# A change to a kernel

A Trainium2 kernel in Tile. Each change is traced through the code before it is run; then its result is given, and at the end why.

## The inputs

From the reference program:

~~~python
D_MODEL = 2048
BATCH = 1
SEQ = 256
DEPTH = 1
HEAD_DIM = 128
N_HEADS = D_MODEL // HEAD_DIM
N_KV_HEADS = 4
ROPE_DIM = HEAD_DIM // 4
ROPE_THETA = 500000.0
N_IDX_HEADS = 16
IDX_DIM = 64
IDX_ROPE_DIM = IDX_DIM // 4
TOPK_MAX = 256
Q_BLOCK = 128
D_RNN = (4 * D_MODEL // 3) // 256 * 256
LRU_BLOCKS = 16
LRU_BLOCK = D_RNN // LRU_BLOCKS
CONV_WIDTH = 4
LRU_C = 8.0
D_FF = (8 * D_MODEL // 3 + 255) // 256 * 256
LN_EPS = 1e-5
DN_ALPHA = (2.0 * DEPTH) ** 0.25
DN_BETA = (8.0 * DEPTH) ** -0.25
IN_WIDTHS = (N_HEADS * HEAD_DIM, N_KV_HEADS * HEAD_DIM, N_KV_HEADS * HEAD_DIM,
             N_IDX_HEADS * IDX_DIM, IDX_DIM, N_IDX_HEADS, D_RNN, D_RNN, 2 * D_MODEL)
IN_TOTAL = sum(IN_WIDTHS)
kernel_name = "hybrid_dsa_rglru_macaron_deepnorm"
_drawn_inputs = setup_inputs
def setup_inputs(seed: int = 0) -> dict:
    key = jax.random.key(seed)
    ks = jax.random.split(key, 24)
    f32 = jnp.float32
    L = DEPTH
    def nrm(k, shape, fan_in, mult=1.0):
        return jax.random.normal(k, shape, f32) * (fan_in ** -0.5) * mult
    def gain(k):
        return 1.0 + 0.02 * jax.random.normal(k, (L, D_MODEL), f32)
    def bias(k, n):
        return 0.02 * jax.random.normal(k, (L, n), f32)
    u = jax.random.uniform(ks[13], (L, D_RNN), f32, minval=0.9, maxval=0.999)
    s = u ** (1.0 / LRU_C)
    lru_lambda = jnp.log(s) - jnp.log1p(-s)
    return {
        "x": jax.random.normal(ks[0], (BATCH, SEQ, D_MODEL), f32),
        "positions": jnp.tile(jnp.arange(SEQ, dtype=jnp.int32)[None, :], (BATCH, 1)),
        "ffn1_w_in": nrm(ks[1], (L, D_MODEL, 2 * D_FF), D_MODEL),
        "ffn1_w_out": nrm(ks[2], (L, D_FF, D_MODEL), D_FF, DN_BETA),
        "ln1_g": gain(ks[3]),
        "ln1_b": bias(ks[4], D_MODEL),
        "w_in": nrm(ks[5], (L, D_MODEL, IN_TOTAL), D_MODEL),
        "conv_w": nrm(ks[6], (L, CONV_WIDTH, D_RNN), CONV_WIDTH),
        "conv_b": bias(ks[7], D_RNN),
        "lru_wa": nrm(ks[8], (L, LRU_BLOCKS, LRU_BLOCK, LRU_BLOCK), LRU_BLOCK),
        "lru_ba": bias(ks[9], D_RNN),
        "lru_wx": nrm(ks[10], (L, LRU_BLOCKS, LRU_BLOCK, LRU_BLOCK), LRU_BLOCK),
        "lru_bx": bias(ks[11], D_RNN),
        "lru_lambda": lru_lambda,
        "w_attn_branch": nrm(ks[12], (L, N_HEADS * HEAD_DIM, D_MODEL), N_HEADS * HEAD_DIM),
        "w_rnn_branch": nrm(ks[14], (L, D_RNN, D_MODEL), D_RNN),
        "w_out": nrm(ks[15], (L, D_MODEL, D_MODEL), D_MODEL, DN_BETA),
        "ln2_g": gain(ks[16]),
        "ln2_b": bias(ks[17], D_MODEL),
        "ffn2_w_in": nrm(ks[18], (L, D_MODEL, 2 * D_FF), D_MODEL),
        "ffn2_w_out": nrm(ks[19], (L, D_FF, D_MODEL), D_FF, DN_BETA),
        "ln3_g": gain(ks[20]),
        "ln3_b": bias(ks[21], D_MODEL),
    }
def setup_inputs(seed=0):
    import zlib
    import numpy as np
    out = dict(_drawn_inputs(seed))
    spreads = {}
    factors = {'ln1_g': 2.724,
     'conv_b': 4.052,
     'lru_ba': 45.345,
     'lru_bx': 34.224,
     'ln2_g': 2.877,
     'ln2_b': 2.797,
     'ln3_g': 8.268,
     'ln3_b': 7.957}
    for name, (base, spread) in spreads.items():
        noise = np.random.default_rng([zlib.crc32(name.encode()), seed]).standard_normal(out[name].shape)
        drawn = base * np.exp(spread * noise) if base else spread * noise
        out[name] = __import__('jax').numpy.asarray(drawn.astype(out[name].dtype))
    for name, factor in factors.items():
        out[name] = (out[name] * factor).astype(out[name].dtype)
    return out
~~~

## The kernel

This version passes the check below. Parts that the changes do not touch are left out, as marked.

~~~python
from collections import deque
from contextlib import ExitStack, nullcontext
import concourse.bass as bass
import concourse.tile as tile
from concourse import mybir
from concourse._compat import with_exitstack
F32 = mybir.dt.float32
F32R = mybir.dt.float32r
I32 = mybir.dt.int32
AF = mybir.ActivationFunctionType
OP = mybir.AluOpType
AX = mybir.AxisListType.X
P = 128
S = 256
D = 2048
FF = 5632
NK = D // P
NKF = FF // P
NBK = NKF // 2
SEGS = ((0, 2), (2, 6), (6, 10), (10, 14), (14, 18), (18, 22))
NH = 16
NKV = 4
NIH = 16
RNN = 2560
NR = RNN // P
EPS = 1e-5
ALPHA = 2.0 ** 0.25
THETA = 500000.0
TOPK = 64
NEG = -1e30
TAKEN = -3e38
ATT_SCALE = 128.0 ** -0.5
WI_SCALE = 16.0 ** -0.5 * 64.0 ** -0.5
LRU_C = 8.0
GRP = 4
TPG = NR // GRP
COLS = {}
# ... lines 38 to 42 left out
NCOLS = _n
LAG = 2
U_BUFS = 53
Z_BUFS = 1
T_BUFS = 8
RAW_BUFS = 5
RAWF_BUFS = 3
WS_BUFS = 1
HL_BUFS = 5
AHEAD = 4
LOADS = 6
FORMS = ("p1q3", "p2", "q5p7", "q4p6")
PIECE = 1024
THREE = (1, 2, 3)
BANKS = {"c": (0, 1), "p1q3": (2, 0), "p2": (0,), "q5p7": (3,), "q4p6": (1, 2)}
FAST_A = (2, 3)
ONE_A = (3,)
# ... lines 60 to 81 left out
def layer_plans():
    plans = [block_plan((), 0)] * 2
    plans += [block_plan((1, 3), 2, 0)] + [block_plan(THREE if n == 4 else (1, 3), 2, 0) for n in (3, 4, 5)]
    plans += [block_plan(THREE, 4, 3)] * (NBK - 6)
    return plans
FILLS = [(g, nb, 2 * p) for g, (b0, b1) in enumerate(SEGS[:-1]) for nb in range(4) for p in range(b1 - b0)]
PLANS = layer_plans()
A_ORDER = (6, 7, None, 4, 5, 0, 1, 2, 3)
A_FAST = {b: () if b == 6 else ONE_A if b in (5, 1) else FAST_A for b in range(8)}
GATE_FAST = ((), (), (), (3,), FAST_A, FAST_A, (), ())
YA_FAST = ((), (0, 1), (0, 1), (0, 1))
YR_FAST = ((0, 1), (0, 1), (0,), (0,))
MG_FAST = ((), (0, 1), (0, 1))
YA_FORMS = (0, 1)
YR_FORMS = (0, 1)
MG_FORMS = (0, 1)
LAG_MG = (7, 4)
assert sum(f == "o" for p in PLANS for f, _ in p) == len(FILLS)
OUT_LAST = ([(nb, k) for nb in (0, 1) for k in (0, 2, 4)] + [(nb, 6) for nb in (0, 1)]
            + [(nb, k) for nb in (2, 3) for k in (0, 2, 4, 6)])
LAG_T = (7, 6)
LAG_LN = 3
WIDE = 2
WARM = 10
LAG_ROPE = 6
def pairs(w):
    return w.rearrange("p (h q) -> p q h", h=2)
class Weights:
# ... lines 110 to 122 left out
    def key(self, i):
        ap, form = self.pieces[i]
        return id(ap) if form else i
    def size(self, i):
        ap, form = self.pieces[i]
        return ap.shape[1] if not form else 512 if form == "p2" else PIECE
    def load_to(self, i, between=None):
        nc = self.nc
        while self.loaded <= min(i, len(self.pieces) - 1):
            ap, form = self.pieces[self.loaded]
            k = self.key(self.loaded)
            if k not in self.raw:
                n = ap.shape[1]
                if form:
                    t = self.fast_pool.tile([P, 2 * PIECE], F32, name=f"rf{self.loaded}", tag="rf", bufs=RAWF_BUFS)
                else:
                    t = self.pool.tile([P, PIECE], F32, name=f"raw{self.loaded}", tag="raw", bufs=RAW_BUFS)
# ... lines 140 to 142 left out
                if self.loaded:
                    nc.sync.dma_start(t[:, :n], ap)
                else:
                    nc.sync.dma_start(t[:, :n // 2], ap[:, :n // 2])
                    nc.sync.dma_start(t[:, n // 2:n], ap[:, n // 2:])
            self.loaded += 1
    def prefetch(self, n):
        nc = self.nc
        done = self.loaded
        for i in range(self.loaded, len(self.pieces)):
            ap, form = self.pieces[i]
            if form and self.key(i) not in self.raw:
                self.loaded, n = i, n - 1
                self.load_to(i)
                if not n:
                    break
        self.loaded = done
    def operand(self, k, form):
        v = self.nc.vector
        b = self.raw[k].rearrange("p (r j c) -> p j r c", r=4, j=4)
        if form == "p1q3":
            t = self.fast_pool.tile([P, PIECE], F32, name=f"ws{self.split}", tag="ws", bufs=WS_BUFS)
# ... lines 165 to 176 left out
    def split_to(self, i, step=PIECE):
        nc = self.nc
        while self.split <= min(i, len(self.pieces) - 1):
# ... lines 180 to 192 left out
            h, l = (self.pool.tile([P, PIECE], F32R, name=f"w{s}{self.split}", tag=f"w{s}", bufs=HL_BUFS)
# ... lines 194 to 228 left out
    def __init__(self):
        self.lanes = {}
    def add(self, lane, gen, width=1):
        self.lanes.setdefault(lane, [deque(), [], width])[0].append(gen)
    def step(self):
        for lane in list(self.lanes):
            queue, active, width = self.lanes[lane]
            for g in list(active):
                if next(g, StopIteration) is StopIteration:
                    active.remove(g)
            if len(active) < width and queue:
                g = queue.popleft()
                if next(g, StopIteration) is not StopIteration:
                    active.append(g)
    def busy(self, lane):
        return lane in self.lanes and bool(self.lanes[lane][0] or self.lanes[lane][1])
    def drain(self, *lanes):
        while any(self.busy(l) for l in lanes):
            self.step()
class Lazy:
    def __init__(self, n, per, make, ahead=1):
        self.n, self.per, self.make, self.ahead = n, per, make, ahead
        self.tiles = []
        self.made = 0
        self.halves = None
    def __len__(self):
        return self.n
    def __getitem__(self, k):
        while self.made < min(self.n // self.per, k // self.per + 1 + self.ahead):
            self.tiles += self.make(self.made)
            self.made += 1
        return self.tiles[k]
@with_exitstack
def tile_layer(ctx, tc, x_fm, x_tm, pos, f1a, f1o, wA, wki, wB, wG, lru, wab, wrb, wo, f2a, f2o,
               cols_d, ln1_g, ln1_b, ln2_g, ln2_b, ln3_g, ln3_b, out):
    nc = tc.nc
    pool = ctx.enter_context(tc.tile_pool(name="sb", bufs=1))
    spill = ctx.enter_context(tc.tile_pool(name="dr", bufs=1, space=bass.MemoryType.DRAM))
    psum = ctx.enter_context(tc.tile_pool(name="ps", bufs=1, space=bass.MemoryType.PSUM))
    ctx.enter_context(tc.manual_schedule(engines={mybir.EngineType.PE, mybir.EngineType.SP, mybir.EngineType.Pool}))
    V, A, T, G = nc.vector, nc.scalar, nc.tensor, nc.gpsimd
    count = [0]
    def name(s):
        count[0] += 1
        return f"{s}{count[0]}"
    def U(s="u", dt=F32):
        return pool.tile([P, 512], dt, name=name(s), tag="u", bufs=U_BUFS)
    def UHL(s):
        return U(s, F32R).rearrange("p (a t) -> p a t", a=2)
    def T1(s="t"):
        return temps.tile([P, S], F32, name=name(s), tag="t", bufs=T_BUFS)
    def SM(n, s="s", dt=F32):
        return pool.tile([P, 32], dt, name=name(s), tag="sm", bufs=21)[:, :n]
    def C(shape, s, dt=F32):
        return pool.tile(shape, dt, name=s)
    def MM():
        return psum.tile([P, 512], F32, name=name("mm"), tag="mm", bufs=4)
    def BP():
        return psum.tile([P, 512], F32, name=name("bp"), tag="bp", bufs=4)
    bg = Background()
    pieces = []
    def plain(aps):
        for ap in aps:
            for o in range(0, ap.shape[1], PIECE):
                pieces.append((ap[:, o:min(ap.shape[1], o + PIECE)], None))
# ... lines 294 to 306 left out
    def ffn_pieces(fa, fo):
        fills = iter(FILLS)
        for n, plan in enumerate(PLANS):
            block_pieces(fa[n], plan, fills, fo)
        for nb, k in OUT_LAST:
            k += 2 * SEGS[-1][0]
            plain([fo[nb][:, k * 512:k * 512 + PIECE]])
# ... lines 314 to 321 left out
    RX, RG = 0, NR
# ... lines 323 to 342 left out
    W = Weights(nc, pool, pieces, bg.step)
    W.wide = lambda: U("wd", F32R)
    W.fast_pool = ctx.enter_context(tc.tile_pool(name="f1", bufs=1))
    temps = ctx.enter_context(tc.tile_pool(name="t", bufs=1))
    xraw = [U("x") for _ in range(NK // 2)]
    def warm_up():
        raw, t = U("wu"), U("wu", F32R)
        V.memset(raw, 1.0)
        V.tensor_copy(t, raw)
        for _ in range(WARM):
            ps = BP()
            T.matmul(ps, t[:, :P], t, start=True, stop=True)
    warm_up()
    def load_x_fm(k2):
        nc.sync.dma_start(xraw[k2], x_fm[:, k2 * 512:(k2 + 1) * 512])
    def split_x(k2):
        r = []
        for c in range(2):
            src = xraw[k2][:, c * S:(c + 1) * S]
            hl = UHL("xs")
            A.activation(hl[:, 0], src, AF.Copy)
            V.tensor_tensor(hl[:, 1], src, hl[:, 0], op=OP.subtract)
            r.append(hl)
        return r
# ... lines 367 to 382 left out
    def col(k, i):
        o, w = COLS[k]
        return cols[:, o + i:o + i + 1]
# ... lines 386 to 393 left out
    def first_consts():
        V.tensor_scalar(ident, jp, 0.0, None, op0=OP.is_equal)
        yield
    def consts():
        V.tensor_scalar(tri, jp, 0.0, NEG, op0=OP.is_gt, op1=OP.mult)
# ... lines 399 to 419 left out
    def recurrent_consts():
# ... lines 421 to 432 left out
        V.tensor_tensor(ya, lam, n, op=OP.max)
        yield
        V.tensor_scalar(ya, ya, 86.0, None, op0=OP.min)
        V.tensor_scalar(n, ya, 1.4426950408889634, 12582912.0, op0=OP.mult, op1=OP.add)
        V.tensor_scalar(n, n, 12582912.0, None, op0=OP.subtract)
        yield
        r = SM(NR)
        V.scalar_tensor_tensor(r, n, 0.693359375, ya, op0=OP.mult, op1=OP.subtract)
# ... lines 441 to 448 left out
        b = SM(NR)
        bi = SM(NR, dt=I32)
        V.tensor_scalar(b, n, -8388608.0, 127.0 * 8388608.0, op0=OP.mult, op1=OP.add)
        V.tensor_copy(bi, b)
        V.tensor_tensor(e, e, bi.bitcast(F32), op=OP.mult)
# ... lines 454 to 456 left out
        V.tensor_scalar(z, e, 2.0, None, op0=OP.add)
        V.reciprocal(z, z)
        V.tensor_tensor(z, z, e, op=OP.mult)
        yield
        V.tensor_tensor(z2, z, z, op=OP.mult)
# ... lines 462 to 468 left out
        V.tensor_tensor(q, q, z, op=OP.mult)
        V.scalar_tensor_tensor(q, q, 2.0, y, op0=OP.mult, op1=OP.add)
# ... lines 471 to 479 left out
    def later(gen, ins):
        while True:
            with tc.issue_after(ins):
                if next(gen, StopIteration) is StopIteration:
                    return
            yield
    def left(src, forms, k):
        s = U("sf")
        a = [v.rearrange("p (t c) -> p t c", t=2) for v in src]
        q = s.rearrange("p (f c) -> p f c", f=4)
        V.tensor_tensor(q[:, 0], a[0][:, 1], a[1][:, 1], op=OP.subtract)
        V.tensor_tensor(q[:, 2], a[0][:, 0], a[0][:, 1], op=OP.subtract)
        V.tensor_tensor(q[:, 1], q[:, 0], a[0][:, 0], op=OP.subtract)
        V.tensor_tensor(q[:, 3], a[1][:, 0], q[:, 1], op=OP.add)
        h, l = U("sh", F32R), U("sl", F32R)
        A.activation(h, s, AF.Copy)
        V.tensor_tensor(l, s, h, op=OP.subtract)
        forms[k] = h, l
    def left_x(forms):
        for q in THREE:
            for k in (2 * q, 2 * q + 1):
                left((xraw[k][:, :S], xraw[k][:, S:]), forms, k)
                yield
    def left_later(src, forms, k):
        yield
        left(src, forms, k)
    def left_again(x, forms, chunks):
        for k in (2 * q + r for q in chunks for r in range(2)):
            f = [T1(), T1()]
            for c in range(2):
                V.tensor_tensor(f[c], x[2 * k + c][:, 0], x[2 * k + c][:, 1], op=OP.add)
            yield
            left(f, forms, k)
            yield
# ... lines 514 to 517 left out
    Y = [[None] * 4 for _ in range(2)]
    def load_x():
        for _ in range(4):
            yield
        for nb in range(4):
            for t in range(2):
                Y[t][nb] = U("y")
                nc.sync.dma_start(Y[t][nb], x_tm[t * P:(t + 1) * P, nb * 512:(nb + 1) * 512])
            yield
        for nb in range(4):
            for t in range(2):
                A.activation(Y[t][nb], Y[t][nb], AF.Copy, scale=ALPHA)
                yield
    bg.add("y", load_x())
    def row(v, nb, s):
        t = U(s)
        G.dma_start(t, bass.AP(tensor=v.tensor, offset=v.offset + nb * 512, ap=[[0, P], [1, 512]]))
        return t
    def residual(g, b, away=None):
        for nb in range(4):
            gr, br = row(g, nb, "gr"), row(b, nb, "br")
            if away:
                for t in range(2):
                    Y[t][nb] = U("y")
                    G.dma_start(Y[t][nb], away[t][nb])
            yield
            for t in range(2):
                y = Y[t][nb]
                V.scalar_tensor_tensor(y, y, ALPHA, gr, op0=OP.mult, op1=OP.mult)
                yield
                V.scalar_tensor_tensor(y, br, ALPHA, y, op0=OP.mult, op1=OP.add)
                yield
    def mmB(ps, x, w, first, last):
        T.matmul(ps, w[0], x.rearrange("p a t -> p (a t)"), start=first, stop=False)
        T.matmul(ps[:, :S], w[1], x[:, 0], start=False, stop=last)
    def blockB(x):
        ps = MM()
        for k in range(len(x)):
            mmB(ps, x[k], W.unit(P), k == 0, k == len(x) - 1)
        return ps
    def three(ps, xh, xl, w, start, stop):
        ps = ps.rearrange("p (q h) -> p q h", h=2)
        T.matmul(ps, xh, w[0], start=start, stop=False)
        T.matmul(ps, xh, w[1], start=False, stop=False)
        T.matmul(ps, xl, w[0], start=False, stop=stop)
    def halves_of(x, t):
        return x[:, 0, t * P:(t + 1) * P], x[:, 1, t * P:(t + 1) * P]
    def tokens(ps, x, t, w, start, stop):
        three(ps, *halves_of(x, t), w, start, stop)
    def together(ops):
        ops = [(ps.rearrange("p (q h) -> p q h", h=2), *rest) for ps, *rest in ops]
        for ps, xh, xl, w, start, stop in ops:
            T.matmul(ps, xh, w[0], start=start, stop=False)
            T.matmul(ps, xl, w[0], start=False, stop=False)
        for ps, xh, xl, w, start, stop in ops:
            T.matmul(ps, xh, w[1], start=False, stop=stop)
# ... lines 574 to 618 left out
            def xop(i, t):
                return [tuple(x[4 * k + 2 * r + i][:, a, t * P:(t + 1) * P] for a in range(2)) for r in range(2)]
            def sop(i):
                return [tuple(v[:, i * P:(i + 1) * P] for v in fs[r]) for r in range(2)]
            def run(ps, ops, start, stop):
                return [(ps, *ops[r], W.unit(S), start and r == 0, stop and r == 1) for r in range(2)]
# ... lines 625 to 636 left out
        def half(t, k, w):
            tokens(ps[t], x[k], t, w, k == 0, k == n - 1)
# ... lines 639 to 658 left out
    def sumB(ps):
        t = T1()
        A.activation(t, ps[:, S:], AF.Copy)
        s = T1()
        V.tensor_tensor(s, ps[:, :S], t, op=OP.add)
        return s
    def split(dst, f):
        A.activation(dst[:, 0], f, AF.Copy)
        V.tensor_tensor(dst[:, 1], f, dst[:, 0], op=OP.subtract)
    stats = {}
    def new_stats(widths=(24, 24)):
        stats["st"] = [SM(30, "st")[:, :n] for n in widths]
    def y_add(ps, nb, t):
        y = Y[t][nb]
        V.scalar_tensor_tensor(y, ps[t], 0.5, y, op0=OP.mult, op1=OP.add)
        V.bn_stats(stats["st"][t][:, nb * 6:nb * 6 + 6], y)
    class Norm:
        last = False
        def chain(self, t):
            if t == 0:
                self.mv, self.r = [], []
            mv, ve, r = SM(2), SM(1), SM(1)
            V.bn_aggr(mv, stats["st"][t])
            V.tensor_scalar(ve, mv[:, 1:2], EPS, None, op0=OP.add)
            G.tensor_tensor(r, ve, mhalf, op=OP.pow)
            self.mv.append(mv[:, 0:1])
            self.r.append(r)
    class InnerNorm(Norm):
        def __init__(self, gk, bk, fast, after):
            self.gk, self.bk, self.fast, self.after = gk, bk, fast, after
            self.hs = Lazy(NK, 4, self.block)
            self.forms = {}
            self.hs.halves = self
        def half(self, t):
            with tc.high_priority():
                self.emit(t)
# ... lines 695 to 719 left out
        def norm(self, nb, t):
            y = Y[t][nb]
            V.tensor_scalar(y, y, self.mv[t], self.r[t], op0=OP.subtract, op1=OP.mult)
        def out(self, k, hl, f, src):
            A.activation(f, src, AF.Identity, scale=col(self.gk, k), bias=col(self.bk, k))
            split(hl, f)
# ... lines 726 to 747 left out
    class OuterNorm(Norm):
        last = True
        def __init__(self, g, b):
            self.g, self.b, self.rows = g, b, []
        def load(self):
            for v in (self.g, self.b):
                t = W.fast_pool.tile([P, D], F32, name=name("row"), tag="rf", bufs=RAWF_BUFS)
                G.tensor_copy(t[:, :1], stats["st"][1][:, 6:7])
                for o in range(0, D, PIECE):
                    G.dma_start(t[:, o:o + PIECE], bass.AP(tensor=v.tensor, offset=v.offset + o, ap=[[0, P], [1, PIECE]]))
                self.rows.append([t[:, nb * 512:(nb + 1) * 512] for nb in range(4)])
        def finish(self):
# ... lines 760 to 765 left out
            def first(t, nb):
                y = Y[t][nb]
                V.scalar_tensor_tensor(y, y, self.mv[t], self.rows[0][nb], op0=OP.subtract, op1=OP.mult)
            def second(t, nb, o=0, w=512):
                y = Y[t][nb][:, o:o + w]
                V.scalar_tensor_tensor(y, y, self.r[t], self.rows[1][nb][:, o:o + w], op0=OP.mult, op1=OP.add)
                leave(t, nb, o, w)
            def leave(t, nb, o=0, w=512):
                nc.sync.dma_start(out[t * P:(t + 1) * P, nb * 512 + o:nb * 512 + o + w], Y[t][nb][:, o:o + w])
            for nb in range(4):
                first(0, nb)
# ... lines 777 to 780 left out
            def by_pe(nb, o=0, w=512):
                ps, y = sums[nb, o], Y[1][nb][:, o:o + w]
                T.matmul(ps, diag, y, start=False, stop=True)
                A.activation(y, ps, AF.Copy)
# ... lines 785 to 798 left out
        def stats_of(*a):
            with tc.high_priority():
                done(*a)
# ... lines 802 to 827 left out
    def out_product(x, ln, forms=None, pair=False):
        def done(nb, ps, t):
            y_add(ps, nb, t)
            if nb == 3:
                ln.chain(t)
        def end(ps, t):
            with tc.high_priority():
                done(3, ps, t)
        if not pair:
            ready = ()
        else:
            ready = [[MM(), MM()] for _ in range(2)]
            for nb, k0 in OUT_LAST[:8]:
                together([(ready[nb][t], *halves_of(x[k], t), w, k == 0, k == len(x) - 1)
                          for k, w in ((k, W.unit(512)) for k in (k0, k0 + 1)) for t in range(2)])
                if k0 == 6:
                    for t in range(2):
                        done(nb, ready[nb], t)
                    if nb == 1 and ln.last:
                        ln.load()
                    elif nb == 1:
                        W.prefetch(2)
        if ln.last:
            last_blocks(x, done)
            ln.finish()
            return
        for nb in range(len(ready), 4):
            if nb == 3:
                ps = blockA(x, lambda ps: end(ps, 0), LAG_LN, ln)
                end(ps, 1)
            else:
                ps, e = blockF(x, forms, block_plan(MG_FAST[nb] if forms is not None else (), 0, 0, len(x) // 4), None)
                if e:
                    ps = joined(ps, e)
                for t in range(2):
                    done(nb, ps, t)
    def ffn(x, forms, ln):
        def gate(c, e, g, i, lag, plain):
            z = W.fast_pool.tile([P, 4 * S], F32, name=name("z"), tag="z", bufs=Z_BUFS)
            z4 = z.rearrange("p (j c) -> p j c", j=4)
            a, b = z4[:, 0:4:2], z4[:, 1:4:2]
            if e:
                p1, p6, p7, q5 = e[0][:, :S], e[0][:, S:], e[1][:, :S], e[1][:, S:]
                A.activation(z4[:, 0], p1, AF.Copy)
                V.tensor_tensor(z4[:, 1], z4[:, 0], p6, op=OP.add)
                V.tensor_tensor(z4[:, 2], z4[:, 1], p7, op=OP.add)
                V.tensor_tensor(b, q5[:, None, :].to_broadcast([P, 2, S]), z4[:, 1:3], op=OP.subtract)
                for t in range(2):
                    w = 512 if plain or t == 0 else S
                    zt = z[:, t * 512:t * 512 + w]
                    V.tensor_tensor(zt, zt, c[t][:, :w], op=OP.add)
                A.activation(a, a, AF.Silu)
            else:
                for t in range(2):
                    A.activation(z4[:, 2 * t], c[t][:, :S], AF.Silu)
                    A.activation(z4[:, 2 * t + 1], c[t][:, S:], AF.Copy)
            V.tensor_tensor(a, a, b, op=OP.mult)
            for _ in range(lag):
                yield
            ps = BP()
            for k in range(2):
                for t in range(2):
                    T.transpose(ps[:, k * S + t * P:k * S + (t + 1) * P], z[:, t * 512 + k * P:t * 512 + (k + 1) * P], ident)
            for k in range(2):
                hl = UHL("g")
                with tc.high_priority() if g is first else nullcontext():
                    split(hl, ps[:, k * S:(k + 1) * S])
                g[i + k] = hl
        g = [[None] * (2 * (b1 - b0)) for b0, b1 in SEGS]
        first = g[0]
        fills = iter(FILLS)
        open_ps = []
        def fill():
            s, nb, k0 = next(fills)
            if k0 == 0:
                open_ps[:] = MM(), MM()
            together([(open_ps[t], *halves_of(g[s][k], t), w, k == 0, k == len(g[s]) - 1)
                      for k, w in ((k, W.unit(512)) for k in (k0, k0 + 1)) for t in range(2)])
            if k0 + 2 == len(g[s]):
                for t in range(2):
                    u = W.fast_pool.tile([P, 512], F32, name=name("yd"), tag="yd", bufs=2)
                    A.activation(u, open_ps[t], AF.Copy, scale=0.5)
                    G.dma_start(Y[t][nb], u, accum_op=OP.add)
        for s, (b0, b1) in enumerate(SEGS):
            for n in range(b0, b1):
                if 2 < n < 6:
                    MM(), MM()
                c, e = blockF(x, forms, PLANS[n], fill)
                task = gate(c, e, g[s], 2 * (n - b0), LAG_T[n == NBK - 1], ("c", 0) in PLANS[n])
                with tc.high_priority():
                    next(task)
                bg.add("gate", task)
        new_stats((24, 30) if ln.last else (24, 24))
        out_product(g[-1], ln, pair=True)
    away = [[spill.tile([P, 512], F32, name=name("ys")) for _ in range(4)] for _ in range(2)]
    def put_away():
        for nb in range(4):
            for t in range(2):
                yield
                G.dma_start(away[t][nb], Y[t][nb])
# ... lines 928 to 942 left out
        V.tensor_tensor(a, t1, cb, op=OP.mult)
        V.tensor_tensor(b, t2, sb, op=OP.mult)
        V.tensor_tensor(d, t2, cb, op=OP.mult)
        V.tensor_tensor(e, t1, sb, op=OP.mult)
        V.tensor_tensor(t1, a, b, op=OP.subtract)
        V.tensor_tensor(t2, d, e, op=OP.add)
    def idx_tab(tab, t):
        return tab[:, t].rearrange("p (a b) -> p a b", b=2)[:, :, 0]
# ... lines 951 to 971 left out
    def stage(ps):
        r = []
        for t in range(2):
            u = U("stg")
            A.activation(u, ps[t], AF.Copy)
            r.append(u)
        return r
    def joined(c, e):
        s = [U("stg") for _ in range(2)]
        p1, p6, p7, q5 = e[0][:, :S], e[0][:, S:], e[1][:, :S], e[1][:, S:]
        A.activation(s[0][:, :S], p1, AF.Copy)
        V.tensor_tensor(s[0][:, S:], s[0][:, :S], p6, op=OP.add)
        V.tensor_tensor(s[1][:, :S], s[0][:, S:], p7, op=OP.add)
        V.tensor_tensor(s[0][:, S:], q5, s[0][:, S:], op=OP.subtract)
        V.tensor_tensor(s[1][:, S:], q5, s[1][:, :S], op=OP.subtract)
        for t in range(2):
            V.tensor_tensor(s[t], s[t], c[t], op=OP.add)
        return s
# ... lines 990 to 1045 left out
        V.tensor_scalar(bt, sc, TAKEN, NEG, op0=OP.not_equal, op1=OP.mult)
# ... lines 1047 to 1077 left out
            T.transpose(ps[:, c * P:(c + 1) * P], s[:, c * P:(c + 1) * P], ident)
        yield
        pT = U("pT")[:, :3 * P]
        A.activation(pT, ps[:, :3 * P], AF.Copy)
        yield
        ps = BP()
        T.matmul(ps[:, :S], v[0][:, g * P:(g + 1) * P], pT[:, :S], start=True, stop=False)
        T.matmul(ps[:, P:S], v[1][:, g * P:(g + 1) * P], pT[:, S:], start=False, stop=True)
        yield
        hl = UHL("ya")
        A.activation(hl[:, 0], ps[:, :S], AF.Copy)
        V.tensor_tensor(hl[:, 1], ps[:, :S], hl[:, 0], op=OP.subtract)
        ya[h] = hl
    for i, b in enumerate(A_ORDER):
        if b is None:
            bg.add("rope", ki_task(sumB(blockB(hs))))
            bg.add("rope", indexer(0))
            continue
        stg = stage(blockA(hs)) if i == 0 else joined(*blockF(hs, ln.forms, block_plan(A_FAST[b], 0, 0), None))
        if b >= 6:
            bg.add("rope", heads_T(stg, qiT, (b - 6) * 2, 8))
        elif b == 5:
            v[0], v[1] = stg
        elif b == 4:
            bg.add("qk", heads_T(stg, kT, 0, 16))
        else:
            bg.add("qk", heads_T(stg, qT, 2 * b, 16))
    def token_tiles():
        return [[spill.tile([P, 512], F32, name=name("gd")) for _ in range(2)] for _ in range(4)]
    ga, gr = token_tiles(), token_tiles()
    gate_forms = ln.forms
    ln = None
    def product(x, forms, fast):
        c, e = blockF(x, forms, block_plan(fast, 0, 0, len(x) // 4), None)
        return (joined(c, e), True) if e else (c, False)
    def gate_block(b):
        s, own = product(hs, gate_forms, GATE_FAST[b])
        dst = (ga + gr)[b]
        for t in range(2):
            u = s[t] if own else U("gt")
            A.activation(u, s[t], AF.Tanh, scale=0.5)
            G.dma_start(dst[t], u)
    def fetch(src):
        r = []
        for t in range(2):
            u = U("gf")
            G.dma_start(u, src[t])
            r.append(u)
        return r
    bg.add("rope", indexer(1))
    bg.add("main", recurrent_consts())
    for h in range(NH):
        bg.add("head", head(h), 4)
    for b in range(6):
        gate_block(b)
    bg.drain("rope", "qk", "head")
    gate_forms, ya_forms = None, {}
    bg.add("left", left_again(ya, ya_forms, YA_FORMS))
    got = fetch(ga[0])
    for nb in range(4):
        g, got = got, fetch(ga[nb + 1]) if nb < 3 else None
        s, _ = product(ya, ya_forms, YA_FAST[nb])
        for t in range(2):
            V.scalar_tensor_tensor(g[t], g[t], 1.0, s[t], op0=OP.add, op1=OP.mult)
            G.dma_start(ga[nb][t], g[t])
    ya = ya_forms = g = s = None
    yr = [None] * NR
    def recur(tiles, last):
        with tc.issue_after(last.ins):
            for _, xg, vw in tiles:
                A.activation(vw[:, :S], vw[:, :S], AF.Sqrt)
            for i, xg, vw in tiles:
                A.activation(vw[:, S:], vw[:, S:], AF.Exp, scale=sm2[:, i:i + 1], bias=sm2[:, i:i + 1])
        yield
        for i, xg, vw in tiles:
            p1, gl, s, w = xg[:, :S], xg[:, S:], vw[:, :S], vw[:, S:]
            V.scalar_tensor_tensor(s, w, 1.0, s, op0=OP.add, op1=OP.mult)
            V.scalar_tensor_tensor(p1, p1, 0.5, s, op0=OP.mult, op1=OP.mult)
            yield
            V.tensor_tensor_scan(s, w, p1, 0.0, op0=OP.mult, op1=OP.add)
            V.tensor_tensor(p1, s, gl, op=OP.mult)
            yield
            hl = UHL("yr")
            split(hl, p1)
            yr[i] = hl
            yield
    def halves(v):
        return v.rearrange("p (h q) -> p h q", h=2)
    def mm3(ps, x, w, first, last):
        ps = ps.rearrange("p (q h) -> p q h", h=2)
        xh, xl = pairs(x[:, 0]), pairs(x[:, 1])
        T.matmul(ps, w[0], xh, start=first, stop=False)
        T.matmul(ps, w[0], xl, start=False, stop=False)
        T.matmul(ps, w[1], xh, start=False, stop=last)
    def in_order(ps):
        return ps.rearrange("p (q h) -> p h q", h=2)
    def strips(banks, x):
        ws = W.unit(P), W.unit(P)
        rows = [slice(32 * c, 32 * c + 32) for c in range(GRP)]
        for n, w in enumerate(ws):
            outs = [b[:, n * S:(n + 1) * S].rearrange("p (q h) -> p q h", h=2) for b in banks]
            for i, j in ((0, 0), (0, 1), (1, 0)):
                for r, ps in zip(rows, outs):
                    T.matmul(ps, w[i][r], pairs(x[r, j]), start=n == i == j == 0, stop=False)
    def block3(x):
        ps = MM()[:, :S]
        for k in range(len(x)):
            mm3(ps, x[k], W.unit(P), k == 0, k == len(x) - 1)
        return in_order(ps)
    xgs, xcs, tiles = {}, {}, []
    def gated(i, vw, t):
        last = A.activation(vw[:, :S], vw[:, S:], AF.Tanh, scale=sp2[:, i:i + 1], bias=sp2[:, i:i + 1])
        V.scalar_tensor_tensor(xgs[i][:, :S], t, 1.0, xgs[i][:, :S], op0=OP.add, op1=OP.mult)
        tiles.append((i, xgs[i], vw))
        return last
    for j in range(NR + LAG):
        if j < NR:
            s = block3(hs)
            xg = U("xg")
            xc = xg[:, :S]
            A.activation(halves(xc), s, AF.Identity, scale=col("conv_w", 3 * NR + j), bias=col("conv_b", j))
            raw = T1()
            A.activation(halves(raw), s, AF.Copy)
            for tap in (2, 1, 0):
                sh = 3 - tap
                V.scalar_tensor_tensor(xc[:, sh:], raw[:, :S - sh], col("conv_w", tap * NR + j), xc[:, sh:],
                                       op0=OP.mult, op1=OP.add)
            hl = UHL("xc")
            split(hl, xc)
            xgs[j] = xg
            xcs[j] = hl
            A.activation(halves(xg[:, S:]), block3(hs), AF.Gelu_apprx_tanh)
        if j >= LAG:
            i = j - LAG
            g, c = divmod(i, TPG)
            if c == 0:
                banks = [BP() for _ in range(GRP)]
                strips(banks, xcs[i])
                continue
            ps = banks[c - 1]
            for n in range(2):
                mm3(ps[:, n * S:(n + 1) * S], xcs[i], W.unit(P), False, n == 1)
            vw, t = U("vw"), T1()
            A.activation(halves(vw[:, S:]), in_order(ps[:, :S]), AF.Tanh, scale=0.5, bias=hba[:, i:i + 1])
            A.activation(halves(t), in_order(ps[:, S:]), AF.Tanh, scale=0.5, bias=hbx[:, i:i + 1])
            gated(i, vw, t)
            if c == TPG - 1:
                i = g * TPG
                ps = MM()
                for n in range(2):
                    for k in (1, 2, 0):
                        k = i + (2 * n + k if k else 0)
                        mm3(ps[:, n * S:(n + 1) * S], xcs[k], W.unit(P), n == 0 and k == i + 1, n == 1 and k == i)
                vw, t, u = U("vw"), T1(), T1()
                for n in range(2):
                    a, b = slice(64 * n, 64 * n + 64), slice(64 - 64 * n, 128 - 64 * n)
                    src = ps[:, n * S:(n + 1) * S]
                    A.activation(halves(vw[a, S:]), in_order(src[a]), AF.Tanh, scale=0.5, bias=hba[a, i:i + 1])
                    A.activation(halves(u[a]), in_order(src[b]), AF.Copy)
                A.activation(t, u, AF.Tanh, scale=0.5, bias=hbx[:, i:i + 1])
                last = gated(i, vw, t)
                bg.add("rec", recur(tiles, last))
                tiles = []
    gate_block(6)
    yr_forms = {}
    bg.add("left", left_again(yr, yr_forms, YR_FORMS))
    gate_block(7)
    hs = None
    got = fetch(gr[0]), fetch(ga[0])
    bg.drain("rec")
    mg, mg_forms = [None] * NK, {}
    def merge(s, nb):
        for _ in range(LAG_MG[nb == 3]):
            yield
        for c2 in range(2):
            ps = BP()
            for c in range(2):
                for t in range(2):
                    T.transpose(ps[:, c * S + t * P:c * S + (t + 1) * P],
                                s[t][:, (2 * c2 + c) * P:(2 * c2 + c + 1) * P], ident)
            for c in range(2):
                hl = UHL("mg")
                split(hl, ps[:, c * S:(c + 1) * S])
                mg[4 * nb + 2 * c2 + c] = hl
    for nb in range(4):
        if nb == 2:
            bg.add("main", residual(ln1_g, ln1_b, away))
        s, _ = product(yr, yr_forms, YR_FAST[nb])
        g, a = got
        for t in range(2):
            V.scalar_tensor_tensor(g[t], g[t], 1.0, s[t], op0=OP.add, op1=OP.mult)
            V.tensor_tensor(g[t], g[t], a[t], op=OP.add)
        bg.add("merge", merge(g, nb))
        got = (fetch(gr[nb + 1]), fetch(ga[nb + 1])) if nb < 3 else None
    yr = yr_forms = g = a = s = None
    bg.add("left", left_again(mg, mg_forms, MG_FORMS))
    new_stats()
    ln = InnerNorm("ln2_g", "ln2_b", THREE, lambda: bg.add("main", residual(ln2_g, ln2_b)))
    out_product(mg, ln, mg_forms)
    mg = mg_forms = None
    ffn(ln.hs, ln.forms, OuterNorm(ln3_g, ln3_b))
def _layout(x, positions, ffn1_w_in, ffn1_w_out, ln1_g, ln1_b, w_in, conv_w, conv_b, lru_wa, lru_ba,
            lru_wx, lru_bx, lru_lambda, w_attn_branch, w_rnn_branch, w_out, ln2_g, ln2_b, ffn2_w_in,
            ffn2_w_out, ln3_g, ln3_b):
    import numpy as np
    def c(a):
        return np.ascontiguousarray(a)
    def paired(v, fast):
        n, _, nk, _ = v.shape
        out = np.empty((n, P, nk * 512), v.dtype)
        for b in range(n):
            out[b] = v[b].reshape(P, nk, 256, 2).transpose(0, 1, 3, 2).reshape(P, -1)
            for q in fast[b]:
                u = v[b][:, 4 * q:4 * q + 4].reshape(P, 2, 2, 2, P, 2)
                out[b][:, q * 2048:(q + 1) * 2048] = u.transpose(0, 5, 1, 2, 3, 4).reshape(P, -1)
        return out
    def f_in(w):
        fast = [sorted({k for f, k in plan if f in FORMS}) for plan in PLANS]
        return paired(w.reshape(NK, P, 2, NBK, 256).transpose(3, 1, 0, 2, 4).reshape(NBK, P, NK, 512), fast)
    def f_out(w):
        return paired(w.reshape(NKF, P, 4, 512).transpose(2, 1, 0, 3), [()] * 4)
    def a_blocks(w, fast):
        n = w.shape[1] // 512
        nk = w.shape[0] // P
        return paired(w.reshape(nk, P, n, 512).transpose(2, 1, 0, 3), fast)
    def b_blocks(w):
        nk, n = w.shape[0] // P, w.shape[1] // P
        v = w.reshape(nk, P, n, P).transpose(2, 0, 1, 3).reshape(nk * n // 16, 16, P, P)
        return c(v.transpose(0, 2, 1, 3)).reshape(nk * n // 16, P, 2048)
    w = w_in[0]
    ki = np.zeros((D, P), w.dtype)
    ki[:, :80] = w[:, 4096:4176]
    heads = np.arange(RNN).reshape(GRP, GRP, RNN // GRP ** 2)
    order = np.concatenate([np.concatenate([h[:, P:].reshape(-1), h[:, :P].reshape(-1)]) for h in heads])
    def recurrent(wa, wx):
        lr = np.zeros((GRP, P, 16, P), wa.dtype)
        for g in range(GRP):
            for c in range(GRP):
                a, x = wa[g * GRP + c], wx[g * GRP + c]
                row = slice(32 * c, 32 * c + 32)
                x_col = slice(32 * (c ^ 2), 32 * (c ^ 2) + 32)
                half = 10 + 3 * (c // 2)
                for n, m, col in ((0, a, row), (1, x, x_col)):
                    lr[g, row, n] = m[P:, :P]
                    lr[g, :, 2 * c + 2 + n] = m[:P, :P]
                    lr[g, :, half + c % 2, col] = m[:P, P:]
                    lr[g, row, half + 2, col] = m[P:, P:]
        return lr.reshape(GRP, P, -1)
    def pc(vec, n):
        return vec.reshape(n, P).T
    def pr(vec):
        return pc(vec.reshape(-1)[order], NR)
    cols = np.concatenate([pc(ln1_g[0], NK), pc(ln1_b[0], NK), pc(ln2_g[0], NK), pc(ln2_b[0], NK)]
                          + [pr(conv_w[0, k]) for k in range(4)]
                          + [pr(a[0]) for a in (conv_b, lru_ba, lru_bx, lru_lambda)], axis=1)
    return dict(
        x_fm=c(x[0].reshape(S, NK, P).transpose(2, 1, 0)).reshape(P, NK * S), x_tm=c(x[0]),
        pos=c(positions[0].reshape(2, P).T),
        f1a=f_in(ffn1_w_in[0]), f1o=f_out(ffn1_w_out[0]), wA=a_blocks(w[:, :4096], [A_FAST[b] for b in range(8)]),
        wki=c(ki.reshape(NK, P, P).transpose(1, 0, 2)).reshape(P, 2048), wB=b_blocks(w[:, 4176:9296].reshape(D, 2, RNN)[:, :, order].reshape(D, -1)),
        wG=a_blocks(w[:, 9296:], GATE_FAST),
        lru=recurrent(lru_wa[0], lru_wx[0]), wab=a_blocks(w_attn_branch[0], YA_FAST),
        wrb=a_blocks(w_rnn_branch[0][order], YR_FAST),
        wo=a_blocks(w_out[0], MG_FAST + ((),)), f2a=f_in(ffn2_w_in[0]), f2o=f_out(ffn2_w_out[0]), cols_d=c(cols),
        ln1_g=c(ln1_g[0]), ln1_b=c(ln1_b[0]), ln2_g=c(ln2_g[0]), ln2_b=c(ln2_b[0]),
        ln3_g=c(ln3_g[0]), ln3_b=c(ln3_b[0]))
def kernel(**inputs):
    import numpy as np
    import concourse.bacc as bacc
    from concourse.bass_utils import run_bass_kernel_spmd
    arrays = _layout(**{k: np.asarray(v) for k, v in inputs.items()})
    nc = bacc.Bacc("TRN2", target_bir_lowering=False, num_devices=1, dynamic_dma_scratch_size=4096)
    args = [nc.dram_tensor(k, a.shape, mybir.dt.from_np(a.dtype), kind="ExternalInput").ap()
            for k, a in arrays.items()]
    args.append(nc.dram_tensor("out", (S, D), F32, kind="ExternalOutput").ap())
    with tile.TileContext(nc) as tc:
        tile_layer(tc, *args)
    r = run_bass_kernel_spmd(nc, [arrays], core_ids=[0])
    return r.results[0]["out"].reshape(1, S, D)
~~~

## The check

Each version is built for the chip and then run in the instruction-level simulator with its race detector on. The run must end, and the outputs must be finite and agree with the reference within bounds. A version can fail by a data race, a semaphore race, a deadlock, NaN or inf, wrong values, a read of memory that it has not written, or a refusal by the build. The simulator fills memory that was never written with NaN and refuses most reads of bytes that still belong to an earlier tile. Tile gives a tile its slot at its first write; tiles of one tag take their slots in the order in which the code first writes them, while other ready work may be reordered; a deadlock over slots is found when the kernel is built.

## Change 1, to the kernel above

~~~diff
--- before.py
+++ after.py
@@ -1275,6 +1275,11 @@
     ln = InnerNorm("ln2_g", "ln2_b", THREE, lambda: bg.add("main", residual(ln2_g, ln2_b)))
     out_product(mg, ln, mg_forms)
     mg = mg_forms = None
+    xb = U("xb").bitcast(mybir.dt.uint16)
+    V.memset(xb, 0)
+    xo = U("xo").bitcast(mybir.dt.uint16)
+    nc.sync.dma_start_transpose(xo.rearrange("p (b t) -> p b t", t=128)[:, :4], xb[:, :512])
+    V.tensor_copy(U("xq").bitcast(mybir.dt.uint16), xo)
     ffn(ln.hs, ln.forms, OuterNorm(ln3_g, ln3_b))
 def _layout(x, positions, ffn1_w_in, ffn1_w_out, ln1_g, ln1_b, w_in, conv_w, conv_b, lru_wa, lru_ba,
             lru_wx, lru_bx, lru_lambda, w_attn_branch, w_rnn_branch, w_out, ln2_g, ln2_b, ffn2_w_in,
~~~

### Trace

1. The diff has one hunk, between `out_product(mg, ln, mg_forms)` and the second `ffn(...)`.
 - `xb`: a `U` tile, tag "u", `[P, 512]` F32, viewed as uint16.
 - `V.memset(xb, 0)`: VectorE write to `xb`.
 - `xo`: a second "u" tile, viewed as uint16.
 - `nc.sync.dma_start_transpose(...)`: SP queue, reads `xb[:, :512]`, writes `[:, :4]` of a rearranged `xo`.
 - `V.tensor_copy(U("xq")..., xo)`: a third "u" tile, written from `xo`.
 No PSUM bank, hand semaphore or existing name is touched.

2. Sizes. A "u" tile is 512 × 4 = 2048 bytes per partition. As uint16 it has 2048 / 2 = 1024 columns. So `xb`, `xo` and the view of `xq` are each `[128, 1024]`. The pool does not grow, because the tag keeps `bufs=U_BUFS`, 53 slots.

3. `V.memset(xb, 0)` covers columns 0 to 1023. The transpose reads `xb[:, :512]`, columns 0 to 511, bytes 0 to 1023. Does the transpose read anything unwritten? No: the memset wrote all of it, and Tile orders the DMA behind the memset as a read after a write on one tile.

4. Legality of the transpose. The element is 2 bytes, the destination is SBUF, the partition count 128 is a multiple of 16, and the queue is SP, which is hardware descriptor generation. The Trainium skill's DMA page asks for exactly these, plus 32-byte alignment; "u" slots are 2048 bytes and both views start at column 0. Input `[128, 512]` holds 4 blocks of 128 columns, and the output `[128, 4, 128]` has the same 65536 elements. Nothing here calls for a refusal.

5. Can a second transposing stream be in flight? The DMA page warns of silent corruption for two such streams. The printed code has no other `dma_start_transpose`; `T.transpose` is a TensorE operation. Remote writes, the other hazard, do not occur with `num_devices=1`. Closed.

6. Slots and ordering. Could the three tiles deadlock tag "u"? `xb` is dead after the transpose, `xo` after the copy, and `xq` after its own write. SP is scheduled by hand, so the transpose stands behind the weight loads issued so far and ahead of later ones. It waits for the memset, which waits for a "u" slot. `mg` and `mg_forms` are last read by matmuls already emitted in `out_product`, so their slots come free without anything behind the transpose. The `InnerNorm` block lines are partly left out, so an exact live count cannot be formed; nothing printed shows a cycle.

7. What does the transpose write in `xo`? `xo.rearrange("p (b t) -> p b t", t=128)` has b = 1024 / 128 = 8 blocks. `[:, :4]` keeps b = 0, 1, 2, 3:
 - b = 0: columns 0 to 127.
 - b = 2: columns 256 to 383.
 - b = 3, the last: columns 384 to 511.
 Written bytes per partition are 0 to 1023. Blocks 4 to 7, columns 512 to 1023, bytes 1024 to 2047, are not written.

8. What does the copy read? The source is `xo` with no slice, so columns 0 to 1023, bytes 0 to 2047. Who writes bytes 1024 to 2047 under the name `xo`? There is no memset of `xo`; the only memset names `xb`. The transpose is the only writer, and it stops at byte 1023. The upper half of each partition is read with no writer.

9. What do those bytes hold? The tag has been through far more than 53 first writes by this point: x tiles, Y, splits, gate tiles, `yr`, `mg`. The slot given to `xo` therefore carries an earlier tile's bytes, and the check refuses such a read. A never-used slot would be a read of unwritten memory, the same class. No schedule helps, since no instruction writes those bytes for this tile.

10. Operands of the copy: both views are uint16 in SBUF with 1024 columns, unit step, on VectorE. It is legal in form. `xq` is never read, so no output value depends on it; the stale data cannot produce wrong outputs, but the read itself still happens.

11. Weighing. Transpose legality, stream exclusivity and the `xb` read close. The slot question shows no cycle. The certain fault is the copy reading columns 512 to 1023 of `xo`, while the transpose fills only 0 to 511. It is met on every schedule. The forecast is a refusal for reading bytes that this tile never wrote.

Verdict before the run: it reads memory that it has not written, or goes out of bounds (chance of passing: 4 in 100).

### Result

The version read memory that it had not written, or went out of bounds.

~~~text
RuntimeError: Attempt to read data for sbuf tensor xo1122_17821 (id: 2879) accessed memory that's potentially conflicting with
  - sf1061_16977 (line 275, id: 2725)
~~~

## Trying a fix

Step 8 found it: `xo1122_17821` (id 2879) is the copy's source; `sf1061_16977` (id 2725), allocated in `U` at line 275, holds its unwritten columns 512 to 1023. The copy must take only the transposed columns; clearing `xo` would merely add bytes nobody needs.

~~~diff
--- before.py
+++ after.py
@@ -1280,5 +1280,5 @@
     xo = U("xo").bitcast(mybir.dt.uint16)
     nc.sync.dma_start_transpose(xo.rearrange("p (b t) -> p b t", t=128)[:, :4], xb[:, :512])
-    V.tensor_copy(U("xq").bitcast(mybir.dt.uint16), xo)
+    V.tensor_copy(U("xq").bitcast(mybir.dt.uint16)[:, :512], xo[:, :512])
     ffn(ln.hs, ln.forms, OuterNorm(ln3_g, ln3_b))
 def _layout(x, positions, ffn1_w_in, ffn1_w_out, ln1_g, ln1_b, w_in, conv_w, conv_b, lru_wa, lru_ba,
~~~

The copy now reads columns 0 to 511 of `xo`, exactly the four blocks of 128 that the transpose writes, and Tile makes it wait for that DMA. Source and destination both have 512 uint16 columns; the unwritten half of `xq` is never read. Slots stay at three "u" tiles. The remaining risk is a fault past the refused read, such as a race on the transpose or a late slot conflict in the second `ffn`; it looks small. Chance of passing: 90 in 100.

The patched version passed the check.

The pass confirms that the copy's unsliced source was the fault: with both sides cut to `[:, :512]` the read equals what the transpose writes. It proves nothing about the values in `xq`, since no printed line reads it, and the patched version was not run on a chip. The patch cures the fault and adds no order beyond the dependence already there. It gives up copying the upper half, which held no transposed data. The printed code shows no second place to mend.

## Why change 1 failed

The rule that decides is the checker's, stated with the check and shown by the refusal: most reads, this VectorE copy's among them, may cover only bytes written for that tile, whatever its slot held before. Before the change these lines were absent, so no copy read a partly filled `xo`. On a chip the full copy would move stale bytes into `xq`, which nothing printed reads; the operands are legal and the output would be unchanged, so only the checker objects (not run on a chip).

The trace in hindsight. The forecast was right, by the right cause. Step 8 decided it, on the extents counted in steps 2 and 7; the list in step 7 leaves out block b = 1, columns 128 to 255, which is written too. Step 9 foresaw that the slot would carry an earlier tile's bytes, and the message confirms it. Step 6 could not form a live count because of left-out `InnerNorm` lines; the run got past the build to the read, so no slot deadlock arose.

To carry over. When a write fills only a slice of a fresh pool tile, compare the bytes that all earlier writes to that tile fill with those that each later instruction reads, counted in one dtype; a memset of the source tile does not cover the destination.
